# Start-up loads split by block, with per-chunk semaphores and the first weight splits interleaved into the first norm

A Trainium2 kernel in raw Bass, reviewed for correctness before it was run.

## The reference

~~~python
import jax
import jax.numpy as jnp
from jax import lax
import numpy as np
D_MODEL = 1024
BATCH = 1
SEQ = 512
DEPTH = 2
N_EVEN = (DEPTH + 1) // 2
N_ODD = DEPTH // 2
F32 = jnp.float32
NORM_EPS = 1e-6
D_FF = 2816
CONV_WIDTH = 4
LRU_WIDTH = D_MODEL // 2
LRU_BLOCKS = 8
LRU_BLOCK = LRU_WIDTH // LRU_BLOCKS
LRU_C = 8.0
RWKV_WIDTH = D_MODEL // 2
RWKV_HEADS = 8
RWKV_HEAD_DIM = RWKV_WIDTH // RWKV_HEADS
DECAY_RANK = 64
ICLR_RANK = 64
GATE_RANK = 128
RWKV_GN_EPS = 64e-5
SHIFT_WIDTH = 3 * RWKV_WIDTH + DECAY_RANK + ICLR_RANK + GATE_RANK
AB_IN = 2 * LRU_WIDTH + SHIFT_WIDTH
AB_MIX = LRU_WIDTH + RWKV_WIDTH
DN_HEADS = 8
DN_HEAD_DIM = 128
DN_WIDTH = DN_HEADS * DN_HEAD_DIM
DN_CHUNK = 64
C_IN = 4 * DN_WIDTH + 2 * DN_HEADS
kernel_name = 'hybrid_rglru_rwkv7_gdn_macaron'
def rmsnorm(x, w, eps=NORM_EPS):
    xf = x.astype(F32)
    y = xf * lax.rsqrt(jnp.mean(xf * xf, axis=-1, keepdims=True) + eps)
    return (y * w.astype(F32)).astype(x.dtype)
def swiglu(x, w_gate, w_up, w_down):
    return (jax.nn.silu(x @ w_gate) * (x @ w_up)) @ w_down
def causal_dwconv(x, w):
    k_w = w.shape[0]
    s = x.shape[1]
    xp = jnp.pad(x, ((0, 0), (k_w - 1, 0), (0, 0)))
    return sum(w[j] * xp[:, j:j + s] for j in range(k_w))
def token_shift(x):
    return jnp.pad(x[:, :-1], ((0, 0), (1, 0), (0, 0)))
def rg_lru(x, gate_a_w, gate_a_b, gate_x_w, gate_x_b, a_param):
    b, s, _ = x.shape
    xb = x.reshape(b, s, LRU_BLOCKS, LRU_BLOCK)
    r = jax.nn.sigmoid(jnp.einsum('bsgi,gij->bsgj', xb, gate_a_w).reshape(b, s, LRU_WIDTH) + gate_a_b)
    i = jax.nn.sigmoid(jnp.einsum('bsgi,gij->bsgj', xb, gate_x_w).reshape(b, s, LRU_WIDTH) + gate_x_b)
    log_a = -LRU_C * r.astype(F32) * jax.nn.softplus(-a_param.astype(F32))
    a = jnp.exp(log_a)
    u = jnp.sqrt(-jnp.expm1(2.0 * log_a)) * (i * x).astype(F32)
    def combine(c1, c2):
        a1, b1 = c1
        a2, b2 = c2
        return a1 * a2, a2 * b1 + b2
    _, h = lax.associative_scan(combine, (a, u), axis=1)
    return h.astype(x.dtype)
def rwkv7_time_mix(p, w0, w2, a0, a2, g2, k_k, k_a, r_k, ln_w, ln_b):
    b, s, _ = p.shape
    R = RWKV_WIDTH
    r = p[..., :R]
    k = p[..., R:2 * R]
    v = p[..., 2 * R:3 * R]
    o1 = 3 * R
    wl = p[..., o1:o1 + DECAY_RANK]
    al = p[..., o1 + DECAY_RANK:o1 + DECAY_RANK + ICLR_RANK]
    gl = p[..., o1 + DECAY_RANK + ICLR_RANK:]
    w_log = -jax.nn.softplus(-(w0 + jnp.tanh(wl) @ w2)) - 0.5
    decay = jnp.exp(-jnp.exp(w_log.astype(F32)))
    a = jax.nn.sigmoid(a0 + al @ a2)
    g = jax.nn.sigmoid(gl) @ g2
    def heads(t):
        return t.astype(F32).reshape(b, s, RWKV_HEADS, RWKV_HEAD_DIM)
    kk = heads(k * k_k)
    kk = kk / jnp.maximum(jnp.sqrt(jnp.sum(kk * kk, axis=-1, keepdims=True)), 1e-12)
    k_mod = k * (1.0 + (a - 1.0) * k_a)
    def time_major(t):
        return jnp.moveaxis(t, 1, 0)
    xs = (time_major(heads(r)), time_major(heads(decay)), time_major(heads(k_mod)),
          time_major(heads(v)), time_major(kk), time_major(heads(a)))
    def step(state, inp):
        r_t, w_t, k_t, v_t, kk_t, a_t = inp
        sa = jnp.einsum('bhvk,bhk->bhv', state, kk_t)
        state = (state * w_t[:, :, None, :]
                 - sa[..., None] * (kk_t * a_t)[:, :, None, :]
                 + v_t[..., None] * k_t[:, :, None, :])
        return state, jnp.einsum('bhvk,bhk->bhv', state, r_t)
    state0 = jnp.zeros((b, RWKV_HEADS, RWKV_HEAD_DIM, RWKV_HEAD_DIM), F32)
    _, y = lax.scan(step, state0, xs)
    y = jnp.moveaxis(y, 0, 1)
    mean = jnp.mean(y, axis=-1, keepdims=True)
    var = jnp.mean(jnp.square(y - mean), axis=-1, keepdims=True)
    yn = ((y - mean) * lax.rsqrt(var + RWKV_GN_EPS)).reshape(b, s, R) * ln_w + ln_b
    bonus = jnp.sum(heads(r) * heads(k_mod) * r_k.astype(F32), axis=-1, keepdims=True) * heads(v)
    return (yn + bonus.reshape(b, s, R)).astype(p.dtype) * g
def mixer_ab(h, w_in, conv_w, conv_b, ga_w, ga_b, gx_w, gx_b, a_param, mu,
             w0, w2, a0, a2, g2, k_k, k_a, r_k, ln_w, ln_b, w_out):
    z = h @ w_in
    L = LRU_WIDTH
    lru_x = z[..., :L]
    lru_gate = z[..., L:2 * L]
    shift_in = z[..., 2 * L:]
    xc = causal_dwconv(lru_x, conv_w) + conv_b
    y_a = rg_lru(xc, ga_w, ga_b, gx_w, gx_b, a_param) * jax.nn.gelu(lru_gate)
    p = shift_in + mu * (token_shift(shift_in) - shift_in)
    y_b = rwkv7_time_mix(p, w0, w2, a0, a2, g2, k_k, k_a, r_k, ln_w, ln_b)
    return jnp.concatenate([y_a, y_b], axis=-1) @ w_out
def gated_delta_rule_chunked(q, k, v, g, beta):
    b, s, nh, dk = q.shape
    dv = v.shape[-1]
    C = DN_CHUNK
    n = s // C
    def chunks(t):
        t = jnp.moveaxis(t.astype(F32), 2, 1)
        return t.reshape(t.shape[:2] + (n, C) + t.shape[3:])
    q, k, v, g, beta = chunks(q), chunks(k), chunks(v), chunks(g), chunks(beta)
    gc = jnp.cumsum(g, axis=-1)
    causal = jnp.tril(jnp.ones((C, C), bool))
    strict = jnp.tril(jnp.ones((C, C), bool), -1)
    decay = jnp.exp(jnp.where(causal, gc[..., :, None] - gc[..., None, :], -jnp.inf))
    kk = jnp.einsum('bhnid,bhnjd->bhnij', k, k)
    A = jnp.where(strict, beta[..., :, None] * kk * decay, 0.0)
    eye = jnp.eye(C, dtype=F32)
    rhs = jnp.concatenate([v * beta[..., None], k * (beta * jnp.exp(gc))[..., None]], axis=-1)
    sol = lax.linalg.triangular_solve(A + eye, rhs, left_side=True, lower=True, unit_diagonal=True)
    u = sol[..., :dv]
    w = sol[..., dv:]
    attn = jnp.einsum('bhnid,bhnjd->bhnij', q, k) * decay
    q_dec = q * jnp.exp(gc)[..., None]
    k_dec = k * jnp.exp(gc[..., -1:] - gc)[..., None]
    chunk_decay = jnp.exp(gc[..., -1])
    xs = tuple(jnp.moveaxis(t, 2, 0) for t in (u, w, q_dec, k_dec, attn, chunk_decay))
    def step(state, inp):
        u_c, w_c, qd_c, kd_c, at_c, cd_c = inp
        v_new = u_c - jnp.einsum('bhck,bhkv->bhcv', w_c, state)
        o = jnp.einsum('bhck,bhkv->bhcv', qd_c, state) + jnp.einsum('bhij,bhjv->bhiv', at_c, v_new)
        state = state * cd_c[..., None, None] + jnp.einsum('bhck,bhcv->bhkv', kd_c, v_new)
        return state, o
    _, o = lax.scan(step, jnp.zeros((b, nh, dk, dv), F32), xs)
    o = jnp.moveaxis(o, 0, 2).reshape(b, nh, s, dv)
    return jnp.moveaxis(o, 1, 2)
def l2norm(t, eps=1e-6):
    tf = t.astype(F32)
    return tf * lax.rsqrt(jnp.sum(tf * tf, axis=-1, keepdims=True) + eps)
def mixer_c(h, w_in, conv_w, A_log, dt_bias, norm_w, w_out):
    b, s, _ = h.shape
    W = DN_WIDTH
    z = h @ w_in
    qkv = jax.nn.silu(causal_dwconv(z[..., :3 * W], conv_w))
    gate = z[..., 3 * W:4 * W].reshape(b, s, DN_HEADS, DN_HEAD_DIM)
    beta = jax.nn.sigmoid(z[..., 4 * W:4 * W + DN_HEADS].astype(F32))
    alpha = z[..., 4 * W + DN_HEADS:].astype(F32)
    g = -jnp.exp(A_log.astype(F32)) * jax.nn.softplus(alpha + dt_bias.astype(F32))
    q = l2norm(qkv[..., :W].reshape(b, s, DN_HEADS, DN_HEAD_DIM)) * (DN_HEAD_DIM ** -0.5)
    k = l2norm(qkv[..., W:2 * W].reshape(b, s, DN_HEADS, DN_HEAD_DIM))
    v = qkv[..., 2 * W:].reshape(b, s, DN_HEADS, DN_HEAD_DIM)
    o = gated_delta_rule_chunked(q, k, v, g, beta)
    o = rmsnorm(o, norm_w) * jax.nn.silu(gate.astype(F32))
    return o.reshape(b, s, W).astype(h.dtype) @ w_out
def setup_inputs(seed: int = 0) -> dict:
    key = jax.random.key(seed)
    ks = iter(jax.random.split(key, 48))
    def nrm(shape, scale):
        return jax.random.normal(next(ks), shape, F32) * scale
    def unif(shape, lo, hi):
        return jax.random.uniform(next(ks), shape, F32, lo, hi)
    E, O, D = N_EVEN, N_ODD, D_MODEL
    a_pow = unif((E, LRU_WIDTH), 0.9, 0.999)
    a_base = a_pow ** (1.0 / LRU_C)
    dt = jnp.exp(unif((O, DN_HEADS), float(np.log(1e-3)), float(np.log(1e-1))))
    return {
        'x': nrm((BATCH, SEQ, D), 1.0),
        'ffn_norm': 1.0 + nrm((DEPTH, 2, D), 0.02),
        'ffn_w_gate': nrm((DEPTH, 2, D, D_FF), D ** -0.5),
        'ffn_w_up': nrm((DEPTH, 2, D, D_FF), D ** -0.5),
        'ffn_w_down': nrm((DEPTH, 2, D_FF, D), D_FF ** -0.5),
        'mix_norm': 1.0 + nrm((DEPTH, D), 0.02),
        'final_norm': 1.0 + nrm((D,), 0.02),
        'ab_w_in': nrm((E, D, AB_IN), D ** -0.5),
        'lru_conv_w': nrm((E, CONV_WIDTH, LRU_WIDTH), CONV_WIDTH ** -0.5),
        'lru_conv_b': nrm((E, LRU_WIDTH), 0.02),
        'lru_gate_a_w': nrm((E, LRU_BLOCKS, LRU_BLOCK, LRU_BLOCK), LRU_BLOCK ** -0.5),
        'lru_gate_a_b': nrm((E, LRU_WIDTH), 0.02),
        'lru_gate_x_w': nrm((E, LRU_BLOCKS, LRU_BLOCK, LRU_BLOCK), LRU_BLOCK ** -0.5),
        'lru_gate_x_b': nrm((E, LRU_WIDTH), 0.02),
        'lru_a_param': jnp.log(a_base) - jnp.log1p(-a_base),
        'rwkv_mu': unif((E, SHIFT_WIDTH), 0.0, 1.0),
        'rwkv_w0': unif((E, RWKV_WIDTH), -6.0, -1.0),
        'rwkv_w2': nrm((E, DECAY_RANK, RWKV_WIDTH), 0.1 * DECAY_RANK ** -0.5),
        'rwkv_a0': nrm((E, RWKV_WIDTH), 0.1),
        'rwkv_a2': nrm((E, ICLR_RANK, RWKV_WIDTH), ICLR_RANK ** -0.5),
        'rwkv_g2': nrm((E, GATE_RANK, RWKV_WIDTH), GATE_RANK ** -0.5),
        'rwkv_k_k': 0.85 + nrm((E, RWKV_WIDTH), 0.02),
        'rwkv_k_a': 1.0 + nrm((E, RWKV_WIDTH), 0.02),
        'rwkv_r_k': nrm((E, RWKV_HEADS, RWKV_HEAD_DIM), 0.1),
        'rwkv_ln_w': 1.0 + nrm((E, RWKV_WIDTH), 0.02),
        'rwkv_ln_b': nrm((E, RWKV_WIDTH), 0.02),
        'ab_w_out': nrm((E, AB_MIX, D), AB_MIX ** -0.5),
        'c_w_in': nrm((O, D, C_IN), D ** -0.5),
        'dn_conv_w': nrm((O, CONV_WIDTH, 3 * DN_WIDTH), CONV_WIDTH ** -0.5),
        'dn_A_log': jnp.log(unif((O, DN_HEADS), 1.0, 16.0)),
        'dn_dt_bias': dt + jnp.log(-jnp.expm1(-dt)),
        'dn_norm': 1.0 + nrm((O, DN_HEAD_DIM), 0.02),
        'c_w_out': nrm((O, DN_WIDTH, D), DN_WIDTH ** -0.5),
    }
def reference(x, ffn_norm, ffn_w_gate, ffn_w_up, ffn_w_down, mix_norm, final_norm,
              ab_w_in, lru_conv_w, lru_conv_b, lru_gate_a_w, lru_gate_a_b, lru_gate_x_w,
              lru_gate_x_b, lru_a_param, rwkv_mu, rwkv_w0, rwkv_w2, rwkv_a0, rwkv_a2,
              rwkv_g2, rwkv_k_k, rwkv_k_a, rwkv_r_k, rwkv_ln_w, rwkv_ln_b, ab_w_out,
              c_w_in, dn_conv_w, dn_A_log, dn_dt_bias, dn_norm, c_w_out):
    for l in range(DEPTH):
        i = l // 2
        x = x + 0.5 * swiglu(rmsnorm(x, ffn_norm[l, 0]), ffn_w_gate[l, 0], ffn_w_up[l, 0], ffn_w_down[l, 0])
        h = rmsnorm(x, mix_norm[l])
        if l % 2 == 0:
            x = x + mixer_ab(h, ab_w_in[i], lru_conv_w[i], lru_conv_b[i], lru_gate_a_w[i],
                             lru_gate_a_b[i], lru_gate_x_w[i], lru_gate_x_b[i], lru_a_param[i],
                             rwkv_mu[i], rwkv_w0[i], rwkv_w2[i], rwkv_a0[i], rwkv_a2[i],
                             rwkv_g2[i], rwkv_k_k[i], rwkv_k_a[i], rwkv_r_k[i], rwkv_ln_w[i],
                             rwkv_ln_b[i], ab_w_out[i])
        else:
            x = x + mixer_c(h, c_w_in[i], dn_conv_w[i], dn_A_log[i], dn_dt_bias[i], dn_norm[i], c_w_out[i])
        x = x + 0.5 * swiglu(rmsnorm(x, ffn_norm[l, 1]), ffn_w_gate[l, 1], ffn_w_up[l, 1], ffn_w_down[l, 1])
    return rmsnorm(x, final_norm)
_drawn_inputs = setup_inputs
def setup_inputs(seed=0):
    import zlib
    import numpy as np
    out = dict(_drawn_inputs(seed))
    spreads = {}
    factors = {'ffn_norm': 3.126,
     'final_norm': 8.993,
     'lru_gate_a_b': 64.0,
     'lru_gate_x_b': 64.0,
     'rwkv_w2': 8.0,
     'rwkv_a0': 3.888,
     'rwkv_k_k': 23.712,
     'rwkv_k_a': 6.165,
     'rwkv_ln_w': 17.071,
     'rwkv_ln_b': 18.062,
     'dn_norm': 33.212,
     'lru_conv_b': 3.229}
    for name, (base, spread) in spreads.items():
        noise = np.random.default_rng([zlib.crc32(name.encode()), seed]).standard_normal(out[name].shape)
        drawn = base * np.exp(spread * noise) if base else spread * noise
        out[name] = jnp.asarray(drawn.astype(out[name].dtype))
    for name, factor in factors.items():
        out[name] = (out[name] * factor).astype(out[name].dtype)
    return out
~~~

## The kernel before

This version passed the check below.

Parts that the change does not touch are left out, as marked.

~~~python
from contextlib import ExitStack, contextmanager
import concourse.bass as bass
import numpy as np
from concourse import mybir
ALU = mybir.AluOpType
ACT = mybir.ActivationFunctionType
F32 = mybir.dt.float32
F32R = mybir.dt.float32r
P = 128
SEQ = 512
D_MODEL = 1024
D_FF = 2816
KB = D_MODEL // P
FB = D_FF // P
HALF_FB = FB // 2
AB_BLOCKS = 22
C_BLOCKS = 32
AB_ORDER = [*range(8), 20, 21, *range(12, 20), *range(8, 12)]
CHUNK = 64
NCHUNK = SEQ // CHUNK
TT = SEQ // P
HEADS = 8
RING = 4
SPLIT = 2
UNIT = HALF_FB * P
EPS = 1e-6
DECAY_C = float(np.exp(-0.5))
PARAMS = {}
# ... lines 29 to 38 left out
NPARAM = sum(n for _, n in PARAMS.values())
CONSTS = ["ident", "ones", "ones_half", "upper", "strict", "pair1", "pair2", "pair4", "pair8", "pair16", "pair32"]
NCONST = len(CONSTS) * P + SEQ
# ... lines 42 to 60 left out
def layout(inputs):
# ... lines 62 to 77 left out
    }
    params = np.empty((P, NPARAM), np.float32)
    for name, (c, n) in PARAMS.items():
        params[:, c:c + n] = packed[name]
    gate, up = (np.stack([blocks(w) for w in v[k].reshape(4, D_MODEL, D_FF)]) for k in ("ffn_w_gate", "ffn_w_up"))
    down = np.stack([blocks(w) for w in v["ffn_w_down"].reshape(4, D_FF, D_MODEL)])
# ... lines 84 to 86 left out
    return {
        "x": np.ascontiguousarray(v["x"][0].reshape(SEQ, KB, P).transpose(2, 1, 0)),
        "params": params, "const": constants(),
        "w_gate": gate, "w_up": up, "w_down": down,
        "ab_in": blocks(v["ab_w_in"][0])[AB_ORDER], "ab_out": blocks(v["ab_w_out"][0]),
# ... lines 92 to 97 left out
def hybrid_trunk_kernel(nc, x, params, const, w_gate, w_up, w_down, ab_in, ab_out, lru_a, lru_x,
                        rwkv_wa, rwkv_g, c_in, c_tail, c_out, out, plan=("ffn0", "ab", "ffn1", "ffn2", "c", "ffn3")):
    units, base = [], {}
    for phase in plan:
        base[phase] = len(units)
        if phase.startswith("ffn"):
            n = int(phase[3])
            for f in range(FB):
                units += [(w_gate[n, f], KB * P), (w_up[n, f], KB * P)]
            for m in range(KB):
                units += [(w_down[n, m, :, h * UNIT:(h + 1) * UNIT], UNIT) for h in range(2)]
        else:
            first, last, count = (ab_in, ab_out, AB_BLOCKS) if phase == "ab" else (c_in, c_out, C_BLOCKS)
            units += [(first[b], KB * P) for b in range(count)]
            units += [(last[m], KB * P) for m in range(KB)]
    n_units = len(units)
    norm_of = {phase: n for n, phase in enumerate(plan)}
    n_norms = len(plan) + 1
# ... lines 116 to 123 left out
    with ExitStack() as ctx:
        arena_words = 53180
        ctx.enter_context(nc.sbuf_tensor("arena", [P, arena_words], F32))
# ... lines 127 to 131 left out
        Q = 4 * SEQ
        X_AT = 0
        H_AT = X_AT + KB * SEQ
        ACT_AT = H_AT + 2 * KB * SEQ
        RAW_AT = ACT_AT + 2 * FB * SEQ
        WS_AT = RAW_AT + RING * UNIT
        TMP_AT = WS_AT + 2 * SPLIT * UNIT
        RSTD_AT = TMP_AT + 4 * SEQ
        ACC_AT = RSTD_AT + SEQ
        CONST_AT = ACC_AT + SEQ
        PARAM_AT = CONST_AT + NCONST
        X = at("X", X_AT, [P, KB, SEQ])
        H = at("H", H_AT, [P, 2, KB, SEQ], F32R)
        H_PARTS = (H[:, 0], H[:, 1])
        HF = at("HF", H_AT, [P, KB, SEQ])
        A = at("A", ACT_AT, [P, 2, FB, SEQ], F32R)
        RAW = at("RAW", RAW_AT, [P, RING, UNIT])
        WS = at("WS", WS_AT, [P, 2, SPLIT, UNIT], F32R)
        GS = at("GS", TMP_AT, [P, 2, SEQ])
        US = at("US", TMP_AT + 2 * SEQ, [P, 2, SEQ])
        RSTD = at("RSTD", RSTD_AT, [P, SEQ])
        ACC = at("ACC", ACC_AT, [P, SEQ])
        CST = at("CST", CONST_AT, [P, NCONST])
        PRM = at("PRM", PARAM_AT, [P, NPARAM])
        def con(name):
            i = CONSTS.index(name) * P
            return CST[:, i:i + P]
        def par(name, i=0):
            c = PARAMS[name][0] + i
            return PRM[:, c:c + 1]
        BANK = [ctx.enter_context(nc.psum_tensor(f"bank{i}", [P, SEQ], F32)) for i in range(8)]
        GATE, UP, DOWN, SQ = BANK[0:2], BANK[2:4], BANK[4:6], BANK[6]
        def sem(name):
            return ctx.enter_context(nc.semaphore(name))
        landed = sem("params_landed")
        w_landed = [sem(f"weights_landed{s}") for s in range(RING)]
        hi_ready = sem("weights_hi_ready")
        lo_ready = sem("weights_lo_ready")
        unit_done = sem("unit_done")
        def pair_of(name):
            return [sem(f"{name}{b}") for b in range(2)]
        gs_ready, us_ready, silu_ready = pair_of("gs_ready"), pair_of("us_ready"), pair_of("silu_ready")
        prod_ready, ahi_ready, act_ready = pair_of("prod_ready"), pair_of("ahi_ready"), pair_of("act_ready")
        x_ready, sq_ready, acc_ready = pair_of("x_ready"), pair_of("sq_ready"), pair_of("acc_ready")
        hw_ready, hhi_ready, h_ready = pair_of("hw_ready"), pair_of("hhi_ready"), pair_of("h_ready")
        sum_ready, rms_ready, rstd_ready = sem("sum_ready"), sem("rms_ready"), sem("rstd_ready")
        acc_clear = sem("acc_clear")
        out_ready, stored = sem("out_ready"), sem("stored")
        vec_step, act_step = sem("vec_step"), sem("act_step")
        block = ctx.enter_context(nc.Block())
        def fits(value):
            return not isinstance(value, int) or value > 0
        def quad(name, at_word):
            return at(name, at_word, [P, 4, SEQ])
        XC, GG = quad("XC", ACT_AT), quad("GG", ACT_AT + Q)
        RG, IG = quad("RG", ACT_AT + 2 * Q), quad("IG", ACT_AT + 3 * Q)
        LA, LU = quad("LA", ACT_AT + 4 * Q), quad("LU", ACT_AT + 5 * Q)
        SIG, AL = quad("SIG", ACT_AT), quad("AL", ACT_AT + 2 * Q)
        CUM, CPRE = quad("CUM", ACT_AT + 3 * Q), quad("CPRE", ACT_AT + 4 * Q)
        PINV = quad("PINV", ACT_AT + 5 * Q)
        LOW = at("LOW", ACT_AT + 7 * Q, [P, 2, SEQ])
        LW = at("LW", ACT_AT + 7 * Q + 2 * SEQ, [P, 2, 4, P])
        WA2 = at("WA2", ACT_AT + 6 * Q, [P, SEQ])
        KF, VF, RF = quad("KF", ACT_AT + 8 * Q), quad("VF", ACT_AT + 9 * Q), quad("RF", ACT_AT + 10 * Q)
        BV, T2, YI = quad("BV", H_AT + Q), quad("T2", H_AT + 2 * Q), quad("YI", H_AT + 3 * Q)
        KKSQ = quad("KKSQ", ACT_AT + 5 * Q)
        KH = quad("KH", H_AT + 3 * Q)
        KT, BT, VT, GT = (quad("KT", ACT_AT + 3 * Q), quad("BT", ACT_AT), quad("VT", ACT_AT + Q),
                          quad("GT", ACT_AT + 6 * Q))
        XTL, XTH = quad("XTL", ACT_AT + 5 * Q), quad("XTH", ACT_AT + 9 * Q)
        MBT = at("MBT", WS_AT, [P, HEADS, SEQ])
        SH = at("SH", ACT_AT + 2 * Q, [P, NCHUNK, 4, CHUNK])
        YF, DF = quad("YF", ACT_AT + 3 * Q), quad("DF", ACT_AT + 9 * Q)
        YA = quad("YA", H_AT)
        MIX_HI = at("MIX_HI", ACT_AT, [P, KB, SEQ], F32R)
        MIX_LO = at("MIX_LO", ACT_AT + 4 * Q, [P, KB, SEQ], F32R)
        INV = [{k: at(f"{k}{b}", RAW_AT + (5 * b + n) * SEQ, [P, TT, P]) for n, k in enumerate(("TT", "TM", "XX", "XT", "IU"))}
               for b in range(2)]
        TKM = [at(f"TKM{b}", TMP_AT + b * SEQ, [P, TT, P]) for b in range(2)]
        MKM = [at(f"MKM{b}", TMP_AT + (2 + b) * SEQ, [P, TT, P]) for b in range(2)]
        TMPQ = quad("TMPQ", TMP_AT)
        PAD = at("PAD", TMP_AT, [P, 2, 516])
        DIFF = at("DIFF", TMP_AT + 2 * 516, [P, SEQ])
        SPARE_AT = (PARAM_AT + NPARAM + 7) // 8 * 8
        G2 = at("G2", SPARE_AT, [P, SEQ])
        SMALL = at("SMALL", SPARE_AT + SEQ, [P, 16, 4])
        PEND = at("PEND", SPARE_AT + SEQ + 64, [P, 4, NCHUNK])
        SDEC = at("SDEC", SPARE_AT + SEQ + 96, [P, 4, CHUNK])
        LRU_SCALE = SMALL[:, 15, :]
        LRU_NSCALE = SMALL[:, 14, :]
# ... lines 222 to 244 left out
        QC, KC = at("QC", ACT_AT, [P, HEADS, SEQ]), at("KC", ACT_AT + 2 * Q, [P, HEADS, SEQ])
        VC, GC_ = at("VC", ACT_AT + 4 * Q, [P, HEADS, SEQ]), at("GATEC", ACT_AT + 6 * Q, [P, HEADS, SEQ])
        SQT = at("SQT", ACT_AT + 8 * Q, [P, 4, 2, SEQ])
        ATT = at("ATT", ACT_AT + 8 * Q, [P, HEADS, TT, P])
        DT, DS = at("DT", ACT_AT + 10 * Q, [P, 2, TT, P]), at("DS", ACT_AT + 10 * Q + 2 * SEQ, [P, 2, TT, P])
        KBETA, EROW = at("KBETA", TMP_AT, [P, 2, SEQ]), at("EROW", TMP_AT + 2 * SEQ, [P, 2, SEQ])
        XTC, KDT = at("XTC", H_AT, [P, HEADS, TT, P]), at("KDT", H_AT + 2 * Q, [P, HEADS, TT, P])
        VTK = at("VTK", WS_AT, [P, HEADS, TT, P])
        SC = at("SC", ACT_AT + 4 * Q, [P, 2, HEADS, P])
        CT = at("CT", SPARE_AT, [P, KB, 2 * HEADS])
        CTS = at("CTS", SPARE_AT + P, [P, 2, KB, 2 * HEADS], F32R)
        TL = at("TL", SPARE_AT + 3 * P, [P, 20, TT, HEADS])
        CD = at("CD", SPARE_AT + 3 * P + 640, [P, HEADS, NCHUNK])
        TF = at("TF", TMP_AT + 4 * SEQ - SEQ, [P, SEQ])
        BETA, GSUM, KDEC = TL[:, 0], TL[:, 1], TL[:, 2]
# ... lines 260 to 262 left out
        tail_scaled, beta_ready, al_act, al_vec, gcum_mm, gtok_ready, kdec_ready, orn_ready = (sem(k) for k in (
            "tail_scaled", "beta_ready", "al_act", "al_vec", "gcum_mm", "gtok_ready", "kdec_ready", "orn_ready"))
        row_mm, kbeta_ready, dd_ready, erow_ready, dexp_ready, dmask_ready = (pair_of(k) for k in (
            "row_mm", "kbeta_ready", "dd_ready", "erow_ready", "dexp_ready", "dmask_ready"))
        kq_mm, att_ready, qk_scaled = (pair_of(k) for k in ("kq_mm", "att_ready", "qk_scaled"))
        inv_base = {"ab": 0, "c": HEADS // 2 if "ab" in plan else 0}
        mat_base = 4 * inv_base["c"]
        used = {k: v if "ab" in plan else 0 for k, v in (
            ("conv_ready", 4), ("silu_done", 4), ("norm_sum_mm", 4), ("inv_norm_ready", 1), ("small_mm", 8), ("decay_ready", 1), ("predict_mm", 14), ("predict_added", 14), ("solve_mm", 8), ("solve_read", 8), ("state_mm", 7), ("state_ready", 7), ("out_mm", 4), ("out_read", 4), ("out_sq_mm", 4), ("out_sq_ready", 4), ("mixed_ready", 4), ("mixed_hi", 4), ("mixed_lo", 4), ("token_mm", 8), ("token_read", 8), ("pad_zero", 2), ("small_weights", 96), ("z_read", 22))}
        def tiles(ap):
            return ap.unsqueeze(1).to_broadcast([P, TT, P])
        def flat(t):
            return t[:, :, :].rearrange("p a b -> p (a b)")
        def last_use(eng, phase):
            if phase.startswith("ffn"):
                for j in range(2):
                    eng.wait_ge(us_ready[j], (ffn_index[phase] + 1) * (FB // 2))
            else:
                eng.wait_ge(z_read, AB_BLOCKS if phase == "ab" else used["z_read"] + C_BLOCKS)
        @block.sync
        def _(sp):
            def load(u, slot, src, cols):
                if fits(u - RING + 1):
                    sp.wait_ge(lo_ready, u - RING + 1)
                sp.dma_start(RAW[:, slot, 0:cols], src).then_inc(w_landed[slot], 16)
            sp.dma_start(X[:, :, :], x).then_inc(landed, 16)
            sp.dma_start(PRM[:, :], params).then_inc(landed, 16)
            sp.dma_start(CST[:, :], const).then_inc(landed, 16)
            for phase in plan:
                u0 = base[phase]
                if phase.startswith("ffn"):
                    n = int(phase[3])
                    for j in range(4):
                        load(u0 + j, (u0 + j) % RING, *units[u0 + j])
                    with sp.Fori(1, FB // 2) as i:
                        for j in range(4):
                            src = (w_gate, w_up)[j % 2][n, 2 * i + j // 2]
                            load(u0 + 4 * i + j, (u0 + j) % RING, src, KB * P)
                    u1 = u0 + 2 * FB
                    with sp.Fori(0, KB // 2) as i:
                        for j in range(4):
                            src = w_down[n, 2 * i + j // 2, :, (j % 2) * UNIT:(j % 2 + 1) * UNIT]
                            load(u1 + 4 * i + j, (u1 + j) % RING, src, UNIT)
                else:
                    count = AB_BLOCKS if phase == "ab" else C_BLOCKS
                    for j in range(count + KB):
                        if phase == "ab" and j == RING:
                            sp.wait_ge(unit_done, u0)
                            for half in range(2):
                                rows = slice(half * CHUNK, (half + 1) * CHUNK)
                                sp.wait_ge(pad_zero, 1)
                                for k, w in enumerate((lru_a, lru_x)):
                                    sp.dma_start(LW[rows, k, :, rows], w[half]).then_inc(small_weights, 16)
                            sp.dma_start(WA2[:, :], rwkv_wa).then_inc(small_weights, 16)
                            sp.dma_start(G2[:, :], rwkv_g).then_inc(small_weights, 16)
                        if phase == "c" and j == RING:
                            sp.wait_ge(unit_done, u0)
                            sp.dma_start(CT[:, :, :], c_tail).then_inc(small_weights, 16)
                        if j == count:
                            for s in range(2):
                                sp.wait_ge(xx_mm[s], 9 * (inv_base[phase] + HEADS // 2))
                        load(u0 + j, (u0 + j) % RING, *units[u0 + j])
            for m in range(KB):
                sp.wait_ge(out_ready, m + 1)
                sp.dma_start(out[m], HF[:, m, :]).then_inc(stored, 16)
            sp.wait_ge(stored, 16 * KB)
        @block.tensor
        def _(pe):
            def unit(bank, c, i, src, rows, first, last, norm=None, ready=None):
                s = c % SPLIT
                pe.wait_ge(lo_ready, c + 4 * i + 1)
                for j, r in enumerate(rows):
                    cols = slice(j * P, (j + 1) * P)
                    if norm is not None:
                        pe.wait_ge(h_ready[r % 2], KB // 2 * norm + r // 2 + 1)
                    if ready is not None:
                        ready(r)
                    pe.matmul(bank[:, :], WS[:, 0, s, cols], src[0][:, r, :], start=first and j == 0, stop=False)
                    pe.matmul(bank[:, :], WS[:, 0, s, cols], src[1][:, r, :], start=False, stop=False)
                    mm = pe.matmul(bank[:, :], WS[:, 1, s, cols], src[0][:, r, :],
                                   start=False, stop=last and j == len(rows) - 1)
                mm.then_inc(unit_done, 1)
            def norm_sum(n):
                pe.wait_ge(acc_ready[0], 4 * (n + 1))
                pe.wait_ge(acc_ready[1], 3 * (n + 1))
                pe.wait_ge(sq_ready[1], 4 * (n + 1))
                if n:
                    pe.wait_ge(rms_ready, n)
                pe.matmul(SQ[:, :], con("ones"), ACC[:, :], start=True, stop=False)
                pe.matmul(SQ[:, :], con("ones"), US[:, 1, :], start=False, stop=True).then_inc(sum_ready, 1)
            def ffn_up(phase, i, j, with_sum=False):
                q = ffn_index[phase] * (FB // 2)
                c = base[phase] + 2 * j
                if fits(q + i):
                    pe.wait_ge(gs_ready[j], q + i)
                unit(GATE[j], c, i, H_PARTS, range(KB), True, True, norm=norm_of[phase])
                if with_sum:
                    norm_sum(norm_of[phase])
                if fits(q + i):
                    pe.wait_ge(us_ready[j], q + i)
                unit(UP[j], c + 1, i, H_PARTS, range(KB), True, True)
            def ffn_down(phase, i, j):
                c = base[phase] + 2 * FB + 2 * j
                pe.wait_ge(x_ready[j], KB // 2 * (norm_of[phase] + 1) + i)
                for k in range(2):
                    unit(DOWN[j], c + k, i, (A[:, 0], A[:, 1]), range(k * HALF_FB, (k + 1) * HALF_FB), k == 0, k == 1)
            def pe_first_inverse(q):
                for s in range(2):
                    pe.wait_ge(xt1_ready[s], q + 1)
# ... lines 372 to 380 left out
                    else:
                        pe.wait_ge(xx_read[s], 9 * q + 2 * l)
                    for j in range(TT):
                        mm = pe.matmul(BANK[4 * s + 3][:, j * P:(j + 1) * P], INV[s]["TM"][:, j, :], INV[s]["XX"][:, j, :],
                                       start=True, stop=True)
                    mm.then_inc(u_mm[s], 1)
                for s in range(2):
                    pe.wait_ge(iu_ready[s], 5 * q + l + 1)
                    if l == 0 and gy:
                        pe.wait_ge(token_read[s], gy)
                    if l < 4:
                        for j in range(TT):
                            mm = pe.matmul(BANK[4 * s][:, j * P:(j + 1) * P], INV[s]["XT"][:, j, :], INV[s]["IU"][:, j, :],
                                           start=True, stop=True)
                        mm.then_inc(xx_mm[s], 1)
                    for j in range(TT):
                        mm = pe.matmul(BANK[4 * s + 1][:, j * P:(j + 1) * P], INV[s]["IU"][:, j, :], INV[s]["XT"][:, j, :],
                                       start=True, stop=True)
                    mm.then_inc(xx_mm[s], 1)
            def mix_out(phase, ready):
                count = AB_BLOCKS if phase == "ab" else C_BLOCKS
                for m in range(KB):
                    pe.wait_ge(x_ready[m % 2], KB // 2 * (norm_of[phase] + 1) + m // 2)
                    unit(DOWN[m % 2], base[phase] + count + m, 0, (MIX_HI, MIX_LO), range(KB), True, True,
                         ready=ready if m == 0 else None)
            pe.wait_ge(landed, 48)
            for phase in plan:
                if phase.startswith("ffn"):
                    ffn_up(phase, 0, 0, with_sum=True)
                    ffn_up(phase, 0, 1)
                    with pe.Fori(1, FB // 2) as i:
                        for j in range(2):
                            ffn_up(phase, i, j)
                    for j in range(2):
                        pe.wait_ge(act_ready[j], (ffn_index[phase] + 1) * (FB // 2))
                    with pe.Fori(0, KB // 2) as i:
                        for j in range(2):
                            ffn_down(phase, i, j)
                if phase == "ab":
                    n, u0 = norm_of[phase], base[phase]
                    for t in range(AB_BLOCKS):
                        if t >= 2:
                            pe.wait_ge(z_read, t - 1)
                        unit(BANK[t % 2], u0 + t, 0, H_PARTS, range(KB), True, True, norm=n if t == 0 else None)
                        if t == 0:
                            norm_sum(n)
                        if t in (8, 10):
                            k = (t - 8) // 2
                            pe.wait_ge(conv_ready, 4)
                            pe.wait_ge(small_weights, 16 * 6)
                            if k:
# ... lines 432 to 710 left out
        def _(act):
            def split_hi(c, i):
                cols = units[c][1]
                act.wait_ge(w_landed[c % RING], 16 * (c // RING + i + 1))
                if fits(c + 4 * i - SPLIT + 1):
# ... lines 716 to 736 left out
                act.wait_ge(gs_ready[j], q + 1)
                act.activation(GS[:, j, :], GS[:, j, :], ACT.Silu).then_inc(silu_ready[j], 1)
            def ffn_hi(phase, i, j):
                q = ffn_index[phase] * (FB // 2) + i
                act.wait_ge(prod_ready[j], q + 1)
                act.activation(A[:, 0, 2 * i + j, :], US[:, j, :], ACT.Copy).then_inc(ahi_ready[j], 1)
            def act_inverse(q, finals):
                for s in range(2):
                    act.wait_ge(x1_mm[s], q + 1)
                    act.activation(INV[s]["XX"][:, :, :], BANK[4 * s][:, :].rearrange("p (t c) -> p t c", t=TT),
                                   ACT.Copy).then_inc(x1_read[s], 1)
                for l in range(5):
                    for s in range(2):
                        if l < 4:
                            act.wait_ge(xx_mm[s], 9 * q + 2 * l + 1)
                            act.activation(INV[s]["XX"][:, :, :], BANK[4 * s][:, :].rearrange("p (t c) -> p t c", t=TT),
                                           ACT.Copy).then_inc(xx_read[s], 1)
                        act.wait_ge(xx_mm[s], 9 * q + 2 * l + (2 if l < 4 else 1))
                        dst = INV[s]["XT"][:, :, :] if l < 4 else finals[s]
                        act.activation(dst, BANK[4 * s + 1][:, :].rearrange("p (t c) -> p t c", t=TT),
                                       ACT.Copy).then_inc(xx_read[s], 1)
            def act_gate(h):
                act.wait_ge(z_read, used["z_read"] + 24 + h + 1)
                act.activation(GC_[:, h, :], GC_[:, h, :], ACT.Silu).then_inc(gate_c, 1)
            step = Steps(act, act_step)
            act.wait_ge(landed, 48)
            split_hi(0, 0)
            split_hi(1, 0)
            for i in range(KB // 2):
                for j in range(2):
                    residual(0, i, j)
            for phase in plan:
                root(norm_of[phase])
                if phase.startswith("ffn"):
                    def up(i, j):
                        split_hi(base[phase] + 2 * j + 2, i)
                        ffn_act(phase, i, j)
                        split_hi(base[phase] + 2 * j + 3, i)
                        ffn_hi(phase, i, j)
                    def down(i, j):
                        for k in range(2):
                            split_next(base[phase] + 2 * FB + 2 * j + 2 + k, i)
                        residual(norm_of[phase] + 1, i, j)
                    def split_next(c, i):
                        if isinstance(i, int):
                            c, i = c + 4 * i, 0
                        if not isinstance(i, int) or c < n_units:
                            split_hi(c, i)
                    with act.Fori(0, FB // 2 - 1) as i:
                        for j in range(2):
                            up(i, j)
                    i = FB // 2 - 1
                    up_last = base[phase] + 4 * i
                    for j in range(2):
                        split_hi(up_last + 2 * j + 2, 0)
                        ffn_act(phase, i, j)
                        split_hi(up_last + 2 * j + 3, 0)
                        ffn_hi(phase, i, j)
                    with act.Fori(0, KB // 2 - 1) as i:
# ... lines 796 to 799 left out
                if phase == "ab":
                    n, u0 = norm_of[phase], base[phase]
                    ap = PRM[:, PARAMS["lru_a_param"][0]:PARAMS["lru_a_param"][0] + 4]
                    step.link(act.activation(SMALL[:, 0, :], ap, ACT.Abs))
                    act.activation(SMALL[:, 1, :], SMALL[:, 0, :], ACT.Exp, scale=-1.0).then_inc(sp_act, 1)
                    act.wait_ge(sp_vec, 1)
                    act.activation(SMALL[:, 3, :], SMALL[:, 2, :], ACT.Ln).then_inc(sp_act, 1)
                    for t in range(AB_BLOCKS):
                        if t + 2 < AB_BLOCKS:
                            split_hi(u0 + t + 2, 0)
                        if 4 <= t < 8:
                            act.wait_ge(z_read, t + 1)
# ... lines 812 to 875 left out
                    act.wait_ge(out_mm, 4)
                    split_hi(u0 + AB_BLOCKS, 0)
                    act.activation(MIX_HI[:, 0:4, :], YA[:, :, :], ACT.Copy).then_inc(ya_hi, 1)
                    for b in range(4):
                        act.wait_ge(dev_ready, b + 1)
                        act.activation(TMPQ[:, b, :], DF[:, b, :], ACT.Square).then_inc(out_sq_ready, 1)
                    split_hi(u0 + AB_BLOCKS + 1, 0)
                    for b in range(4):
                        act.wait_ge(out_sq_mm, b + 1)
# ... lines 885 to 890 left out
                if phase == "c":
# ... lines 892 to 894 left out
                    for t in range(-1, C_BLOCKS):
                        if t + 3 < C_BLOCKS:
                            split_hi(u0 + t + 3, 0)
                        if 0 <= t < 24:
                            act.wait_ge(conv_ready, used["conv_ready"] + t + 1)
# ... lines 900 to 917 left out
                        if t == 29:
# ... lines 919 to 921 left out
                            al = PARAMS["dn_A_log"][0]
                            act.activation(TL[:, 9, 0, :], PRM[:, al:al + HEADS], ACT.Exp).then_inc(al_act, 1)
                            act.wait_ge(al_vec, 1)
                            act.activation(TL[:, 8], TL[:, 7], ACT.Ln).then_inc(al_act, 1)
# ... lines 926 to 962 left out
                    act.wait_ge(out_read, used["out_read"] + NCHUNK)
                    split_hi(u0 + C_BLOCKS, 0)
                    split_hi(u0 + C_BLOCKS + 1, 0)
                    def norm_buffer(h):
                        return (DT if h % 4 < 2 else DS)[:, h % 2].rearrange("p t c -> p (t c)")
# ... lines 968 to 985 left out
                if phase in ("ab", "c"):
                    c0 = base[phase] + (AB_BLOCKS if phase == "ab" else C_BLOCKS)
                    act.wait_ge(mixer_done[phase], 1)
                    for m in range(KB):
                        if c0 + m + 2 < n_units:
                            split_hi(c0 + m + 2, 0)
                        residual(norm_of[phase] + 1, m // 2, m % 2)
            root(n_norms - 1)
# ... lines 994 to 1050 left out
        def _(vec):
            def split_lo(c, i):
                cols = units[c][1]
                vec.wait_ge(hi_ready, c + 4 * i + 1)
                vec.tensor_tensor(WS[:, 1, c % SPLIT, 0:cols], RAW[:, c % RING, 0:cols],
                                  WS[:, 0, c % SPLIT, 0:cols].bitcast(F32), ALU.subtract).then_inc(lo_ready, 1)
            def split_next(c, i):
                if isinstance(i, int):
                    c, i = c + 4 * i, 0
                if not isinstance(i, int) or c < n_units:
                    split_lo(c, i)
            def residual_add(n, i, j, bank, factor, done):
                vec.wait_ge(unit_done, done)
                vec.scalar_tensor_tensor(X[:, 2 * i + j, :], bank[:, :], factor, X[:, 2 * i + j, :],
                                         ALU.mult, ALU.add).then_inc(x_ready[j], 1)
            def residual_split(n, i, j):
# ... lines 1067 to 1071 left out
                vec.tensor_scalar(GS[:, j, :], X[:, 2 * i + j, :],
                                  PRM[:, w:w + 1] if isinstance(i, int) else PRM[:, bass.ds(w, 1)],
                                  None, ALU.mult).then_inc(hw_ready[j], 1)
                vec.wait_ge(hhi_ready[j], q + 1)
# ... lines 1076 to 1084 left out
                    vec.wait_ge((prod_ready, act_ready)[k][j], q)
                vec.tensor_tensor((GS, US)[k][:, j, :], (GATE, UP)[k][j][:, :], RSTD[:, :],
                                  ALU.mult).then_inc((gs_ready, us_ready)[k][j], 1)
            def product(phase, i, j):
                q = ffn_index[phase] * (FB // 2) + i
                vec.wait_ge(silu_ready[j], q + 1)
                vec.wait_ge(us_ready[j], q + 1)
                vec.tensor_tensor(US[:, j, :], GS[:, j, :], US[:, j, :], ALU.mult).then_inc(prod_ready[j], 1)
            def product_lo(phase, i, j):
                q = ffn_index[phase] * (FB // 2) + i
                vec.wait_ge(ahi_ready[j], q + 1)
                vec.tensor_tensor(A[:, 1, 2 * i + j, :], US[:, j, :], A[:, 0, 2 * i + j, :].bitcast(F32),
                                  ALU.subtract).then_inc(act_ready[j], 1)
            def vec_inverse(q):
                for l in range(5):
                    for s in range(2):
                        vec.wait_ge(u_mm[s], 5 * q + l + 1)
                        vec.tensor_tensor(INV[s]["IU"][:, :, :], tiles(con("ident")),
                                          BANK[4 * s + 3][:, :].rearrange("p (t c) -> p t c", t=TT),
                                          ALU.subtract).then_inc(iu_ready[s], 1)
            def unit_vectors(h):
                for k, t in enumerate((QC, KC)):
                    vec.wait_ge(inv_norm_ready, used["inv_norm_ready"] + 2 * h + k + 1)
                    vec.tensor_tensor(t[:, h, :], t[:, h, :], SQT[:, h % 4, k, :], ALU.mult).then_inc(l2_done, 1)
            step = Steps(vec, vec_step)
            vec.wait_ge(landed, 48)
            split_lo(0, 0)
            split_lo(1, 0)
            for i in range(KB // 2):
                for j in range(2):
                    vec.sem_inc(x_ready[j], 1)
                    residual_split(0, i, j)
            for phase in plan:
                inverse_root(norm_of[phase])
                vec.wait_ge(rstd_ready, norm_of[phase] + 1)
                if phase.startswith("ffn"):
                    def up(i, j, c):
                        scaled(phase, i, j, 0)
                        split_lo(c + 2 * j + 2, 0 if isinstance(i, int) else i)
                        scaled(phase, i, j, 1)
                        product(phase, i, j)
                        split_lo(c + 2 * j + 3, 0 if isinstance(i, int) else i)
                        product_lo(phase, i, j)
                    def down(i, j):
                        c = base[phase] + 2 * FB + 2 * j
                        split_next(c + 2, i)
                        residual_add(norm_of[phase] + 1, i, j, DOWN[j], 0.5, c + 4 * i + 2)
                        split_next(c + 3, i)
                        if norm_of[phase] + 1 < n_norms - 1:
                            residual_split(norm_of[phase] + 1, i, j)
                    for j in range(2):
                        up(0, j, base[phase])
                    with vec.Fori(1, FB // 2 - 1) as i:
                        for j in range(2):
                            up(i, j, base[phase])
                    for j in range(2):
                        up(FB // 2 - 1, j, base[phase] + 4 * (FB // 2 - 1))
                    with vec.Fori(0, KB // 2 - 1) as i:
# ... lines 1143 to 1146 left out
                if phase == "ab":
# ... lines 1148 to 1153 left out
                    S = [SMALL[:, k, :] for k in range(16)]
# ... lines 1155 to 1164 left out
                    step.link(vec.tensor_tensor(S[7], S[7], S[6], ALU.mult))
                    ap = PRM[:, PARAMS["lru_a_param"][0]:PARAMS["lru_a_param"][0] + 4]
                    step.link(vec.tensor_scalar(S[8], ap, -1.0, 0.0, ALU.mult, ALU.max))
                    step.link(vec.tensor_tensor(S[7], S[7], S[8], ALU.add))
# ... lines 1169 to 1171 left out
                    for t in range(AB_BLOCKS):
# ... lines 1173 to 1179 left out
                        if t + 2 < AB_BLOCKS:
                            split_lo(u0 + t + 2, 0)
                        vec.wait_ge(z_read, t + 1)
                        if t < 4:
# ... lines 1184 to 1307 left out
                    vec.tensor_tensor(MIX_LO[:, 0:4, :], YA[:, :, :], MIX_HI[:, 0:4, :].bitcast(F32), ALU.subtract).then_inc(ya_lo, 1)
                    split_lo(u0 + AB_BLOCKS, 0)
                    split_lo(u0 + AB_BLOCKS + 1, 0)
                    def mixed_rest(b):
                        vec.wait_ge(mixed_hi, b + 1)
# ... lines 1313 to 1327 left out
                if phase == "c":
# ... lines 1329 to 1335 left out
                    def tail():
# ... lines 1337 to 1341 left out
                        db = PARAMS["dn_dt_bias"][0]
                        vec.tensor_tensor(TL[:, 4], TL[:, 11], PRM[:, db:db + HEADS].unsqueeze(1).to_broadcast([P, TT, HEADS]),
                                          ALU.add).then_inc(tail_scaled, 1)
                        vec.wait_ge(al_act, 1)
# ... lines 1346 to 1361 left out
                    for t in range(C_BLOCKS):
# ... lines 1363 to 1372 left out
                        if t + 2 < C_BLOCKS:
                            split_lo(u0 + t + 2, 0)
                        if t < 24:
                            vec.wait_ge(z_read, used["z_read"] + t + 1)
# ... lines 1377 to 1434 left out
                    for c in range(NCHUNK):
# ... lines 1436 to 1445 left out
                        if c < NCHUNK - 1:
# ... lines 1447 to 1454 left out
                            vec.wait_ge(state_ready, used["state_ready"] + 2 * c + 2)
                    split_lo(u0 + C_BLOCKS, 0)
                    split_lo(u0 + C_BLOCKS + 1, 0)
                    for h in range(HEADS):
                        vec.wait_ge(orn_ready, h + 1)
# ... lines 1460 to 1472 left out
                if phase in ("ab", "c"):
                    c0 = base[phase] + (AB_BLOCKS if phase == "ab" else C_BLOCKS)
                    for m in range(KB):
                        residual_add(norm_of[phase] + 1, m // 2, m % 2, DOWN[m % 2], 1.0, c0 + m + 1)
                        if c0 + m + 2 < n_units:
                            split_lo(c0 + m + 2, 0)
                        if norm_of[phase] + 1 < n_norms - 1:
                            residual_split(norm_of[phase] + 1, m // 2, m % 2)
# ... lines 1481 to 1483 left out
            for m in range(KB):
                w = norm_cols[n] + m
                vec.scalar_tensor_tensor(HF[:, m, :], X[:, m, :], PRM[:, w:w + 1], RSTD[:, :],
                                         ALU.mult, ALU.mult).then_inc(out_ready, 1)
def kernel(**inputs):
# ... lines 1489 to 1494 left out
    args = [nc.dram_tensor(f"in_{k}", a.shape, _mybir.dt.from_np(a.dtype), kind="ExternalInput").ap()
            for k, a in arrays.items()]
    args.append(nc.dram_tensor("out_0_dram", (KB, P, SEQ), _mybir.dt.float32, kind="ExternalOutput").ap())
# ... lines 1498 to 1502 left out
~~~

## The change

The change shortens the start of the kernel. It no longer holds PE, ACT and the vector engine until the parameters, all of X and the constants have landed. X arrives as four two-block DMAs with their own semaphores, the parameters and weight unit 0 are queued early, and the constants go last. The first residual squares and norm scaling start on the first X chunk, and the splits of weight units 0 and 1 are placed between later chunks. Only the first matmul that uses the constants, and the vector engine before its main loop, wait for the constants.

~~~diff
--- before.py
+++ after.py
@@ -162,9 +162,10 @@
         BANK = [ctx.enter_context(nc.psum_tensor(f"bank{i}", [P, SEQ], F32)) for i in range(8)]
         GATE, UP, DOWN, SQ = BANK[0:2], BANK[2:4], BANK[4:6], BANK[6]
         def sem(name):
             return ctx.enter_context(nc.semaphore(name))
-        landed = sem("params_landed")
+        landed = sem("constants_landed")
+        x_landed = [sem(f"x_landed{i}") for i in range(KB // 2)]
         w_landed = [sem(f"weights_landed{s}") for s in range(RING)]
         hi_ready = sem("weights_hi_ready")
         lo_ready = sem("weights_lo_ready")
         unit_done = sem("unit_done")
@@ -284,16 +285,19 @@
             def load(u, slot, src, cols):
                 if fits(u - RING + 1):
                     sp.wait_ge(lo_ready, u - RING + 1)
                 sp.dma_start(RAW[:, slot, 0:cols], src).then_inc(w_landed[slot], 16)
-            sp.dma_start(X[:, :, :], x).then_inc(landed, 16)
-            sp.dma_start(PRM[:, :], params).then_inc(landed, 16)
+            sp.dma_start(PRM[:, :], params).then_inc(x_landed[0], 16)
+            for i in range(KB // 2):
+                sp.dma_start(X[:, 2 * i:2 * i + 2, :], x[:, 2 * i:2 * i + 2, :]).then_inc(x_landed[i], 16)
+                if i == 0:
+                    load(0, 0, *units[0])
             sp.dma_start(CST[:, :], const).then_inc(landed, 16)
             for phase in plan:
                 u0 = base[phase]
                 if phase.startswith("ffn"):
                     n = int(phase[3])
-                    for j in range(4):
+                    for j in range(0 if u0 else 1, 4):
                         load(u0 + j, (u0 + j) % RING, *units[u0 + j])
                     with sp.Fori(1, FB // 2) as i:
                         for j in range(4):
                             src = (w_gate, w_up)[j % 2][n, 2 * i + j // 2]
@@ -304,9 +308,9 @@
                             src = w_down[n, 2 * i + j // 2, :, (j % 2) * UNIT:(j % 2 + 1) * UNIT]
                             load(u1 + 4 * i + j, (u1 + j) % RING, src, UNIT)
                 else:
                     count = AB_BLOCKS if phase == "ab" else C_BLOCKS
-                    for j in range(count + KB):
+                    for j in range(0 if u0 else 1, count + KB):
                         if phase == "ab" and j == RING:
                             sp.wait_ge(unit_done, u0)
                             for half in range(2):
                                 rows = slice(half * CHUNK, (half + 1) * CHUNK)
@@ -342,8 +346,10 @@
                     mm = pe.matmul(bank[:, :], WS[:, 1, s, cols], src[0][:, r, :],
                                    start=False, stop=last and j == len(rows) - 1)
                 mm.then_inc(unit_done, 1)
             def norm_sum(n):
+                if n == 0:
+                    pe.wait_ge(landed, 16)
                 pe.wait_ge(acc_ready[0], 4 * (n + 1))
                 pe.wait_ge(acc_ready[1], 3 * (n + 1))
                 pe.wait_ge(sq_ready[1], 4 * (n + 1))
                 if n:
@@ -402,9 +408,8 @@
                 for m in range(KB):
                     pe.wait_ge(x_ready[m % 2], KB // 2 * (norm_of[phase] + 1) + m // 2)
                     unit(DOWN[m % 2], base[phase] + count + m, 0, (MIX_HI, MIX_LO), range(KB), True, True,
                          ready=ready if m == 0 else None)
-            pe.wait_ge(landed, 48)
             for phase in plan:
                 if phase.startswith("ffn"):
                     ffn_up(phase, 0, 0, with_sum=True)
                     ffn_up(phase, 0, 1)
@@ -758,12 +763,14 @@
             def act_gate(h):
                 act.wait_ge(z_read, used["z_read"] + 24 + h + 1)
                 act.activation(GC_[:, h, :], GC_[:, h, :], ACT.Silu).then_inc(gate_c, 1)
             step = Steps(act, act_step)
-            act.wait_ge(landed, 48)
-            split_hi(0, 0)
-            split_hi(1, 0)
+            act.wait_ge(x_landed[0], 32)
             for i in range(KB // 2):
+                if i == 1:
+                    split_hi(0, 0)
+                if i == 3:
+                    split_hi(1, 0)
                 for j in range(2):
                     residual(0, i, j)
             for phase in plan:
                 root(norm_of[phase])
@@ -1106,15 +1113,18 @@
                 for k, t in enumerate((QC, KC)):
                     vec.wait_ge(inv_norm_ready, used["inv_norm_ready"] + 2 * h + k + 1)
                     vec.tensor_tensor(t[:, h, :], t[:, h, :], SQT[:, h % 4, k, :], ALU.mult).then_inc(l2_done, 1)
             step = Steps(vec, vec_step)
-            vec.wait_ge(landed, 48)
-            split_lo(0, 0)
-            split_lo(1, 0)
             for i in range(KB // 2):
+                vec.wait_ge(x_landed[i], 32 if i == 0 else 16)
+                if i == 1:
+                    split_lo(0, 0)
+                if i == 3:
+                    split_lo(1, 0)
                 for j in range(2):
                     vec.sem_inc(x_ready[j], 1)
                     residual_split(0, i, j)
+            vec.wait_ge(landed, 16)
             for phase in plan:
                 inverse_root(norm_of[phase])
                 vec.wait_ge(rstd_ready, norm_of[phase] + 1)
                 if phase.startswith("ffn"):
~~~

## The check

The check is the build for the chip, then a run in the instruction-level simulator with its race detector on. The run must end, and the outputs must be finite and agree with the reference within bounds. The ways it can end:

A. it passes
B. a data race: two accesses to the same memory (SBUF, PSUM or DRAM) that nothing orders, a PSUM bank conflict among them
C. a semaphore race: a wait that different increments can meet, or an increment or clear that is not ordered with a wait and can change what the wait sees
D. deadlock or hang: instructions wait on each other for ever, whether the build finds the cycle, the simulator stops, or the run times out
E. NaN or inf turns up in an output or on the way
F. wrong values: finite, but they differ from the reference by more than the check allows
G. a read of memory that was never written or still holds another tile's data, or an access out of bounds
H. the build refuses the kernel: no space, an operand or instruction that the hardware rules do not allow, or a check of the builder such as low-precision accumulation
I. the chip stops the program with an error

## The review, before the run

**Parameters and X, direct readers.**
- `x_landed[0]` receives 16 from the PRM DMA and 16 from X blocks 0–1. ACT and the vector engine both wait for 32, the full sum, so neither DMA can be partly landed.
- `x_landed[1..3]` each get one DMA and one wait of 16. The Trainium skill's "DMA: Bandwidth & Descriptors" page says only the full count proves that data landed, and every new wait uses it.
- The slices `2 * i:2 * i + 2` for i = 0..3 cover blocks 0–7 once, with the same shape on both sides.

**X chunks 1–3 on ACT.** This is the least direct ordering. ACT waits only on `x_landed[0]`, so its later X reads rest on the chain DMA → `vec.wait_ge(x_landed[i], ...)` → `vec.sem_inc(x_ready[j], 1)` → ACT's `x_ready` wait in `residual`.
- The wait and the increment are in program order on one sequencer. The increment need not vouch for any earlier vector operation.
- The body of ACT's `residual` is not shown. It needs an `x_ready` wait for every later norm, and the start-up `sem_inc` exists to make the counts line up.
- Transitive ordering is already relied on: PE reads ACT's `WS[:, 0]` after waiting only on `lo_ready`.

**Constants.**
- `landed` now totals 16, and every visible wait on it asks for 16.
- PE's early `unit(GATE[0], ...)` touches only WS and H. The first `con("ones")` is in `norm_sum(0)`, behind `pe.wait_ge(landed, 16)`. `n` is a Python integer, and any first phase has norm 0.
- The vector engine waits before `inverse_root`; visible `con("ident")` uses come later.
- ACT has no direct wait, but `root(0)` follows `sum_ready`, which follows PE's wait.

**GpSimd.** About 56 lines between the ACT and vector blocks are hidden and may be a GpSimd block. A leftover wait for `landed` 48 there would hang. The shown hunks account for every line offset, so that region is unchanged. Work there that starts from `sq_ready` would inherit ACT's parameter wait. This remains the main open risk.

**Weight loads.**
- `load(0, 0, *units[0])` runs once. `range(0 if u0 else 1, ...)` skips unit 0 only in the phase whose base is 0, in both branches.
- Unit 0 therefore adds 16 once to `w_landed[0]`, and `split_hi(0, 0)` waits for 16. Units 1–3 need no ring wait, since `u - RING + 1` is at most 0. Unit 4 waits for `lo_ready` 1.
- SP waits for nothing before CST and units 1–3, so the start-up queue cannot block.

**Cycle check.**
- i = 0: the vector engine raises `x_ready` and runs both `residual_split` calls. ACT answers with `residual(0, 0, 0)` and `residual(0, 0, 1)`.
- i = 1: ACT runs `split_hi(0, 0)` and raises `hi_ready` to 1, then the vector engine runs `split_lo(0, 0)`.
- i = 3: the same happens for unit 1 with `hi_ready` 2. Neither start-up split waits on `unit_done`, because `c - SPLIT + 1` is −1 and 0.
- Both engines place the splits at the same positions. The down loop already alternates splits and residuals this way.
- PE needs `lo_ready` 1 and then all `h_ready` counts for GATE, and `lo_ready` 2 for UP. Nothing at start-up waits on PE. Increment totals on `hi_ready`, `lo_ready`, `x_ready` and `w_landed` are unchanged.

**Memory reuse.** The splits touch RAW and WS, while the residual work uses X, H, GS, US and ACC. The arena shows these as disjoint, so the new interleaving creates no overlap.

**Build and numerics.** Four more semaphores are taken. The visible declarations are below the 256 on the core in the Trainium skill's quick reference, of which some are reserved, though some declarations are hidden. The arithmetic and its accumulation order do not change.

Chances: A 91, B 3, C 1, D 3, E 0.3, F 0.5, G 0.4, H 0.7, I 0.1.

Forecast: A

## The result

The version passed the check.

## An earlier try

An earlier version of this change deadlocked:

~~~text
DeadlockException: Deadlock detected!
simulate(): machine quiescent with 41 timeline(s) still parked — deadlock:
  core 0 I-12161: parked on DeviceAcquire { device: Engine { engine: Activation, component: WAIT_STAGE }, role: OTHER, parts: DeviceParts { mask: 65535, mode: 0 } }
  core 0 I-1348: parked on DeviceAcquire { device: Engine { engine: PE, component: WAIT_STAGE }, role: OTHER, parts: DeviceParts { mask: 65535, mode: 0 } }
  core 0 I-1348: parked on SemWait { wait: SyncWait { sync_type: semaphore, id: 145, ant_name: Some("small_weights"), wait_mode: sem_ge_imm, wait_value: Some(96), wait_reg: None }, receive_overhead_ns: 29 }
  core 0 I-1349: parked on DeviceAcquire { device: Engine { engine: PE, component: WAIT_STAGE }, role: OTHER, parts: DeviceParts { mask: 65535, mode: 0 } }
  core 0 I-1350: parked on DeviceAcquire { device: Engine { engine: PE, component: WAIT_STAGE }, role: OTHER, parts: DeviceParts { mask: 65535, mode: 0 } }
  core 0 I-1351: parked on DeviceAcquire { device: Engine { engine: PE, component: WAIT_STAGE }, role: OTHER, parts: DeviceParts { mask: 65535, mode: 0 } }
[cut]
~~~

From that version to this one:

~~~diff
--- before.py
+++ after.py
@@ -304,18 +304,33 @@
                             load(u0 + 4 * i + j, (u0 + j) % RING, src, KB * P)
                     u1 = u0 + 2 * FB
                     with sp.Fori(0, KB // 2) as i:
                         for j in range(4):
                             src = w_down[n, 2 * i + j // 2, :, (j % 2) * UNIT:(j % 2 + 1) * UNIT]
                             load(u1 + 4 * i + j, (u1 + j) % RING, src, UNIT)
                 else:
                     count = AB_BLOCKS if phase == "ab" else C_BLOCKS
                     for j in range(0 if u0 else 1, count + KB):
+                        if phase == "ab" and j == RING:
+                            sp.wait_ge(unit_done, u0)
+                            for half in range(2):
+                                rows = slice(half * CHUNK, (half + 1) * CHUNK)
+                                sp.wait_ge(pad_zero, 1)
+                                for k, w in enumerate((lru_a, lru_x)):
+                                    sp.dma_start(LW[rows, k, :, rows], w[half]).then_inc(small_weights, 16)
+                            sp.dma_start(WA2[:, :], rwkv_wa).then_inc(small_weights, 16)
+                            sp.dma_start(G2[:, :], rwkv_g).then_inc(small_weights, 16)
+                        if phase == "c" and j == RING:
+                            sp.wait_ge(unit_done, u0)
+                            sp.dma_start(CT[:, :, :], c_tail).then_inc(small_weights, 16)
+                        if j == count:
+                            for s in range(2):
+                                sp.wait_ge(xx_mm[s], 9 * (inv_base[phase] + HEADS // 2))
                         load(u0 + j, (u0 + j) % RING, *units[u0 + j])
             for m in range(KB):
                 sp.wait_ge(out_ready, m + 1)
                 sp.dma_start(out[m], HF[:, m, :]).then_inc(stored, 16)
             sp.wait_ge(stored, 16 * KB)
         @block.tensor
         def _(pe):
             def unit(bank, c, i, src, rows, first, last, norm=None, ready=None):
                 s = c % SPLIT
~~~

## Which parts matter

Each of these was run through the same check:

- the change without its part at lines 288 to 295 (from `sp.dma_start(X[:, :, :], x).then_inc(landed, 16)`) of the kernel before: deadlocked ("DeadlockException: Deadlock detected! / simulate(): machine quiescent with 6 timeline(s) still parked — deadlock: /   core 0 I-12041: parked on SemWait { wait: SyncWait { sync_type: semaphore, id: 110, ant_name: Some("weights_lo_ready"), wait_mode: sem_ge_reg, wait_value: None, wait_reg: Some("SP_tmp_153") }, receive_overhead_ns: 0 }")
- the change without its part at lines 1110 to 1117 (from `vec.wait_ge(landed, 48)`) of the kernel before: deadlocked ("DeadlockException: Deadlock detected! / simulate(): machine quiescent with 11 timeline(s) still parked — deadlock: /   core 0 I-12040: parked on SemWait { wait: SyncWait { sync_type: semaphore, id: 110, ant_name: Some("weights_lo_ready"), wait_mode: sem_ge_reg, wait_value: None, wait_reg: Some("SP_tmp_156") }, receive_overhead_ns: 0 }")

## Why

**The start-up semaphores were re-divided, and every count closes.**
- Constants: SP adds 16 to `landed` for CST. `norm_sum(0)` waits with `pe.wait_ge(landed, 16)`, and the vector engine waits with `vec.wait_ge(landed, 16)` before `inverse_root`.
- First chunk: `x_landed[0]` gets 16 from PRM and 16 from X blocks 0–1. Both readers wait for 32.
- Later chunks: `x_landed[1..3]` each get 16, and the vector engine waits for 16.

Two runs show that producer and waiters must move together.

**Without the SP part.** SP issues X, PRM and CST on `landed` and then units 0–3. In its `Fori`, unit 4 needs `lo_ready` ≥ 4 − 4 + 1 = 1. The vector engine's first wait is trip 0's `vec.wait_ge(x_landed[i], 32 if i == 0 else 16)`, and its first `split_lo` comes only at `i == 1`. Nothing raises `x_landed`, so no `lo_ready` ever comes. The message shows a register-valued wait on `weights_lo_ready`, as that loop would have.

**Without the vector part.** That engine's first wait is again `vec.wait_ge(landed, 48)`. SP raises `landed` only to 16, at CST, and later reaches the same `Fori` wait. The vector engine never splits, so SP parks on `lo_ready` again.

**Split order.** In the passing version both engines do chunk 0 first, split unit 0 at `i == 1`, and split unit 1 at `i == 3`. If the vector engine kept `split_lo(0, 0)` first, it would wait for `hi_ready` 1. ACT raises that only after `residual(0, 0, j)`, which should wait for the vector engine's `x_ready`. If it does, that is a cycle even with the right `landed` count. It was not run alone, and the second run does not test it, because that run stops at 48 first.

**Unit 0.** `load(0, 0, *units[0])` runs early, and `range(0 if u0 else 1, 4)` skips it in the phase with base 0. Without the skip, slot 0 would be loaded twice. `w_landed[0]` would then hold an extra 16, so unit 4's split could pass on unit 0's second load (not run). The first run reverts the skip and the early load together, so it does not test this.

**The mixer loop.** The same range edit sits above the mixers' side loads, and the earlier try lost those loads. In SP's order they come at `j == RING`, before unit u0 + 4. Four LW transfers plus WA2 and G2 give 6 × 16 = 96. PE's `pe.wait_ge(small_weights, 16 * 6)` comes under `t in (8, 10)`. With no DMA raising it, PE parks on `small_weights` with value 96, as printed. This version restores the block. Starting at 0 or 1 still reaches `j == RING` and `j == count`. The try also lacked the `xx_mm` waits, which keep weight loads off the `INV` tiles at `RAW_AT`. The printed stall does not test them.

**Chunks 1–3 on ACT.** ACT waits only for `x_landed[0]`. The link for later chunks is `vec.wait_ge(x_landed[i], ...)`, then `vec.sem_inc(x_ready[j], 1)`, then `residual`. The body of `residual` is left out. The pass with the race detector on supports the link, but no run tests it alone.

**Not settled.** No run isolates the split positions, the unit 0 skip, PE's constant wait, or the separate `x_landed` semaphores.

## On a chip

No chip run and no timing is shown, so the gain at start-up is open. The Trainium skill's "DMA: Bandwidth & Descriptors" page says that only the full count proves a transfer landed; the new waits meet this in the code, with 32 for the two transfers on `x_landed[0]` and 16 for each other one.

## The review in hindsight

The forecast was right. Two steps decided it. One was the count per semaphore: "`x_landed[0]` receives 16 from the PRM DMA and 16 from X blocks 0–1", and "`landed` now totals 16, and every visible wait on it asks for 16". By the code, the two runs with a part left out break these counts, though the wait printed for each is SP's on `weights_lo_ready`. The other was the cycle check, "Both engines place the splits at the same positions", which closes the order that a vector engine left splitting first would break.

The review also said that the range edit skips unit 0 "only in the phase whose base is 0, in both branches". It did not say that the side loads and the `xx_mm` waits under that mixer loop still run when the range starts at 0 or 1. That is the region the earlier try broke; the context lines of the change show the start of it unchanged.

A leftover wait of 48 in the region left out was rightly held open as a possible hang. The pass closes it. The `x_ready` wait inside `residual` was inferred from the counts and named as such.

## What to carry to other kernels

When one landing semaphore is divided into several, list each producer's increments and each engine's waits again. Both runs here that left one engine's part unmoved hung, and the wait printed for them was SP's on `weights_lo_ready`, a step away from the semaphore whose count was wrong. When a loop header is edited, compare its whole body before and after: the earlier try lost the side loads in that loop, and PE then waited for 96 that no DMA would raise. For a DMA wait, check that its count includes the full sum of the transfers that may be in flight on that semaphore together with the one it waits for.
